# A change to a kernel

A Trainium2 kernel in Tile. Each change is traced through the code before it is run; then its result is given, and at the end why.

## The inputs

From the reference program:

~~~python
D_MODEL = 1024
BATCH = 1
SEQ = 256
DEPTH = 1
ATTN_HEADS = 8
HEAD_DIM = D_MODEL // 16
ATTN_WIDTH = ATTN_HEADS * HEAD_DIM
ROPE_DIM = HEAD_DIM // 4
ROPE_THETA = 500000.0
MOBA_BLOCK = 256
MOBA_TOP_K = 3
QUERY_CHUNK = 64
POOL_WINDOWS = (2, 4, 8, 16)
POOL_GROUPS = len(POOL_WINDOWS)
POOL_WIDTH = D_MODEL // 2
POOL_GROUP_DIM = POOL_WIDTH // POOL_GROUPS
N_BRANCHES = 2
IN_WIDTH = 3 * ATTN_WIDTH + POOL_WIDTH + N_BRANCHES * D_MODEL
D_FF = 2816
CONV_WIDTH = 3
EPS = 1e-6
NEG_INF = -1e30
MIX_WIDTH = D_MODEL
CONV_CH = MIX_WIDTH // 2
RWKV_CH = MIX_WIDTH - CONV_CH
RWKV_HEAD = 64
RWKV_HEADS = RWKV_CH // RWKV_HEAD
CONV_WIDTH_2 = 31
LORA_W = 64
LORA_A = 64
LORA_G = 128
RWKV_PROJ = 3 * RWKV_CH + LORA_W + LORA_A + LORA_G
IN_PROJ = 2 * CONV_CH + RWKV_PROJ
RWKV_SPLITS = [RWKV_CH, 2 * RWKV_CH, 3 * RWKV_CH, 3 * RWKV_CH + LORA_W, 3 * RWKV_CH + LORA_W + LORA_A]
PEER_HEADS = 8
PEER_NKEYS = 128
PEER_EXPERTS = PEER_NKEYS * PEER_NKEYS
PEER_DQ = 256
def setup_inputs(seed=0):
    out = dict(first_inputs(seed))
    for name, value in second_inputs(seed + 1).items():
        if name != "x":
            out[name + "_2"] = value
    return out
def setup_inputs(seed=0):
    import zlib
    import numpy as np
    out = dict(_drawn_inputs(seed))
    spreads = {}
    factors = {'norm_mix_g': 4.576,
     'b_gate': 2.944,
     'q_norm_g': 8.0,
     'k_norm_g': 8.0,
     'norm_ffn_g': 3.805,
     'conv_b': 3.99,
     'ada_b_2': 3.942,
     'norm_mix_g_2': 7.234,
     'conv_dw_b_2': 64.0,
     'conv_ln_w_2': 64.0,
     'conv_ln_b_2': 64.0,
     'rwkv_w2_2': 35.688,
     'rwkv_a0_2': 5.326,
     'rwkv_k_k_2': 41.128,
     'rwkv_k_a_2': 5.36,
     'rwkv_gn_w_2': 64.0,
     'rwkv_gn_b_2': 64.0,
     'norm_ffn_g_2': 64.0,
     'final_g_2': 8.066,
     'conv_dw_w_2': 4.813,
     'rwkv_w0_2': 7.643,
     'peer_w_q_2': 8.0,
     'peer_sub_keys_2': 8.0,
     'peer_u_2': 8.0,
     'peer_v_2': 8.0}
    for name, (base, spread) in spreads.items():
        noise = np.random.default_rng([zlib.crc32(name.encode()), seed]).standard_normal(out[name].shape)
        drawn = base * np.exp(spread * noise) if base else spread * noise
        out[name] = __import__('jax').numpy.asarray(drawn.astype(out[name].dtype))
    for name, factor in factors.items():
        out[name] = (out[name] * factor).astype(out[name].dtype)
    return out
~~~

## The kernel

This version passes the check below. Parts that the changes do not touch are left out, as marked.

~~~python
from contextlib import ExitStack
import numpy as np
import concourse.bass as bass
import concourse.tile as tile
from concourse import mybir
F32 = mybir.dt.float32
F32R = mybir.dt.float32r
BF16 = mybir.dt.bfloat16
U32 = mybir.dt.uint32
AF = mybir.ActivationFunctionType
OP = mybir.AluOpType
AX = mybir.AxisListType
PSUM = bass.MemoryType.PSUM
T = 256
D = 1024
KD = 8
# ... lines 17 to 23 stand in the diff
    ("conv_dw_w_2", 124), ("conv_dw_b_2", 4), ("conv_ln_w_2", 4), ("conv_ln_b_2", 4),
    ("rwkv_mu_2", 14), ("rwkv_w0_2", 4), ("rwkv_a0_2", 4), ("rwkv_k_k_2", 4),
    ("rwkv_k_a_2", 4), ("rwkv_r_k_2", 4), ("rwkv_gn_w_2", 4), ("rwkv_gn_b_2", 4),
# ... lines 27 to 33 left out
def shape_constants():
# ... lines 35 to 37 left out
    def put(name, a):
        a = np.asarray(a, np.float32).reshape(128, -1)
        out.append((name, a))
# ... lines 41 to 43 left out
    put("ones64", (p[:, None] // 64 == p[None, :] // 64))
    put("causal", np.where(p[None, :] <= p[:, None], 0.0, NEG))
    put("id64", (p[:, None] % 64 == c[None, :]))
    strict = (p[:, None] % 64) < c[None, :]
    put("strict", strict)
    incl = (p[:, None] % 64) <= c[None, :]
# ... lines 50 to 58 stand in the diff
    cs, sn = np.cos(ang), np.sin(ang)
    put("rot_c", np.concatenate([cs, cs], 1).reshape(2, 128, 16).transpose(1, 0, 2))
    put("rot_s", np.concatenate([-sn, sn], 1).reshape(2, 128, 16).transpose(1, 0, 2))
    t = np.arange(16)
    cnt = np.stack([1.0 / np.minimum(t + 1, w) for w in (2, 4, 8, 16)]).reshape(1, -1)
    put("count", np.broadcast_to(cnt, (128, 64)))
    put("reset", np.broadcast_to((np.arange(T) % C != 0)[None, :], (128, T)))
    return out
CONSTS = shape_constants()
COFF, _n = {}, 0
for _name, _a in CONSTS:
    COFF[_name] = (_n, _a.shape[1])
# ... lines 71 to 78 stand in the diff
def blocks(w):
    w = np.asarray(w)
    kt, nt = w.shape[0] // 128, w.shape[1] // 128
    b = w.reshape(kt, 128, nt, 128).transpose(2, 0, 1, 3).reshape(-1, 16, 128, 128)
    return b.transpose(0, 2, 1, 3)
class Kern:
    def __init__(self, ctx, tc, a, out, stop=None, dbg=None):
        self.tc, self.nc, self.a, self.out = tc, tc.nc, a, out
        self.stop, self.dbg = stop, dbg or {}
        e = ctx.enter_context
        self.cp = e(tc.tile_pool(name="const", bufs=1))
        self.wp = e(tc.tile_pool(name="weights", bufs=1))
# ... lines 91 to 94 left out
        self.raw, self.ahead = [], []
        self.src = self.sources()
        self.due, self.n_due, self.now = [], 0, 0.0
        self.turn = {}
        self.second = False
        self.extra = None
    def c(self, name):
        o, n = COFF[name]
        return self.keep[:, o:o + n] if o < 256 else self.cst[:, o - 256:o - 256 + n]
    def v(self, name, i=None, n=1):
        o, w = VOFF[name]
        return self.vec[:, o:o + w] if i is None else self.vec[:, o + i:o + i + n]
    def split(self, hi, lo, src):
        self.nc.scalar.copy(hi, src)
        self.nc.vector.tensor_sub(lo, src, hi.bitcast(F32))
# ... lines 110 to 113 left out
    def fetch(self):
        src = next(self.src, None)
        if src is None:
            return
        raw = self.slot("raw", RAW, [128, 2048], F32)
# ... lines 119 to 121 left out
    def slot(self, tag, bufs, shape, dt):
        more = self.extra[tag] if self.extra else 0
# ... lines 124 to 127 left out
        return self.extra["pool"].tile(shape, dt, tag=tag, name=tag, bufs=more)
    def unit(self):
        depth = AHEAD + (self.extra["whi"] if self.extra else 0)
        while len(self.ahead) < depth:
# ... lines 132 to 135 left out
            raw, u = self.raw.pop(0)
# ... lines 137 to 144 left out
    def at(self, delay, f):
        self.n_due += 1
        self.due.append((self.now + delay, self.n_due, f))
# ... lines 148 to 157 left out
    def flow(self, steps, then=None):
        d = next(steps, None)
        if d is not None:
            self.at(d, lambda: self.flow(steps, then))
        elif then:
            then()
    def mm3(self, out, w, x, start, stop):
        mm = self.nc.tensor.matmul
# ... lines 166 to 171 left out
    def linear(self, xs, out):
        n, k = len(xs), 0
        while k < n:
# ... lines 175 to 178 left out
            self.mm3(out, w, xs[k:k + m], k == 0, k + m == n)
            self.pos += m
            k += m
            self.tick(m / 8)
# ... lines 183 to 193 stand in the diff
            for tt in range(2):
                self.nc.tensor.matmul(ps[:, tt:tt + 1], sq[:, tt * 128:tt * 128 + 128], self.mean,
                                      start=k == tt == 0, stop=k == KD - 1, skip_group_check=True)
        self.at(delay, f)
# ... lines 198 to 203 left out
        for tt in range(2):
# ... lines 205 to 208 left out
        self.nc.scalar.activation(out, src, AF.Sqrt, bias=self.eps[:src.shape[0], e:e + 1])
        self.nc.vector.reciprocal(out, out)
    def save(self, name, t):
        if name in self.dbg:
            self.nc.sync.dma_start(self.dbg[name], t)
    def run(self):
# ... lines 215 to 217 left out
        self.u3 = [cp.tile([128, KD, T], F32R, name=n) for n in ("u3hi", "u3lo")]
# ... lines 219 to 224 left out
        with ExitStack() as s:
            cp2 = s.enter_context(tc.tile_pool(name="const2", bufs=1))
            self.cst = cp2.tile([128, NCONST - 256], F32, name="cst")
            self.vec = cp2.tile([128, NVEC], F32, name="vec")
            self.x = cp2.tile([128, KD, T], F32, name="x")
            self.rstd2 = cp2.tile([128, 2], F32, name="rstd2")
            nc.scalar.dma_start(self.vec, self.a["vecs"])
            for k in range(0, KD, 2):
                nc.sync.dma_start(self.x[:, k:k + 2], self.a["x"][:, k:k + 2])
# ... lines 234 to 240 stand in the diff
            self.save("mod", self.mod)
            if self.stop == 1:
                return
            with ExitStack() as s2:
                self.ps = s2.enter_context(tc.tile_pool(name="ps2", bufs=1, space=PSUM))
                self.act = s2.enter_context(tc.tile_pool(name="act2", bufs=1))
                self.block2(self.rstd2)
# ... lines 248 to 260 stand in the diff
    def ada_begin(self):
        nc = self.nc
        cb = self.act.tile([128, D], F32, name="cb")
        nc.scalar.dma_start(cb, bass.AP(tensor=self.a["c_2"].tensor, offset=self.a["c_2"].offset,
                                        ap=[[0, 128], [1, D]]))
        nc.scalar.activation(cb, cb, AF.Silu)
        mraw = self.act.tile([128, 48], F32, name="mraw")
        def step(m):
            def f():
                w = self.act.tile([128, D], F32, tag="ada", name="ada", bufs=3)
                nc.gpsimd.dma_start(w, self.a["ada_w_2"][m])
                junk = self.act.tile([128, D], F32, tag="junk", name="junk", bufs=1)
                nc.vector.scalar_tensor_tensor(junk, w, 1.0, cb, op0=OP.mult, op1=OP.mult,
                                               accum_out=mraw[:, m:m + 1])
                if m == 47:
                    nc.vector.tensor_add(self.mod, mraw, self.v("ada_b_2"))
# ... lines 277 to 284 left out
    def block1(self):
# ... lines 286 to 290 left out
        for i, n in enumerate(("q_norm_g", "k_norm_g")):
            src = self.a[n]
# ... lines 293 to 306 left out
    def attention(self, gq):
# ... lines 308 to 312 left out
        for g in range(3):
            ps = [self.mm_bank() for _ in range(2)]
# ... lines 315 to 347 left out
                rb = act.tile([128, 8, 16], F32, tag="rb", name="rb", bufs=2)
# ... lines 349 to 380 left out
            S = act.tile([128, 384], F32, tag="S", name="S", bufs=3)
# ... lines 382 to 394 left out
                nc.tensor.transpose(pP[:, i * 128:(i + 1) * 128], keep[h][:, i * 128:(i + 1) * 128], self.c("ident"))
# ... lines 396 to 414 left out
        rb = act.tile([128, T], F32, name="rbc")
# ... lines 416 to 430 left out
                nx = act.tile([128, 16 + T], F32, tag="ps", name="pacc", bufs=4)
# ... lines 432 to 440 left out
            def f(g=g, cur=cur):
                pm = self.mm_bank("sm")[:, :T]
                nc.tensor.matmul(pm, wpl[:, g], cur[:, 16:], start=True, stop=True)
                sc = self.v("pool_scale", g)
                nc.scalar.activation(phi[:, g], pm, AF.Copy, scale=sc)
                nc.vector.scalar_tensor_tensor(plo[:, g], pm, sc, phi[:, g].bitcast(F32),
                                               op0=OP.mult, op1=OP.subtract)
# ... lines 448 to 456 left out
    def branches(self, act):
# ... lines 458 to 460 left out
        for m in range(KD):
            pa = self.mm_bank()[:, :T]
            pb = self.mm_bank()[:, :T]
# ... lines 464 to 473 left out
        for m in range(KD):
            ps = self.mm_bank()[:, :T]
# ... lines 476 to 479 left out
    def ffn(self, act):
# ... lines 481 to 484 left out
        rb = act.tile([128, T], F32, name="frb")
        for ft in range(22):
            ps = self.mm_bank().rearrange("p (a t) -> p a t", a=2)
# ... lines 488 to 508 left out
        for m in range(KD):
            if m == 4:
                self.extra = None
            ps = self.mm_bank()[:, :T]
# ... lines 513 to 519 left out
        nc.vector.tensor_copy(self.rstd2, self.rms_end())
    def modulated(self, rstd, gs, sh, hi, lo):
# ... lines 522 to 534 stand in the diff
                for b, h in ((0, sw), (1, 1 - sw)):
                    f(2 * b + i, slice(64 * h, 64 * h + 64), b, i)
    def block2(self, rstd):
        nc, act, x = self.nc, self.act, self.x
        self.second = True
        mod = self.mod.rearrange("p (a b) -> p a b", a=6)
        gs = act.tile([128, 2, KD], F32, name="gs")
        for i, n in ((0, "norm_mix_g_2"), (1, "norm_ffn_g_2")):
            nc.vector.scalar_tensor_tensor(gs[:, i], mod[:, 3 * i + 1], 1.0, self.v(n), op0=OP.add, op1=OP.mult)
        hi, lo = self.u3
        ux = self.modulated(rstd, gs[:, 0], mod[:, 0], hi, lo)
        nmu = act.tile([128, 14], F32, name="nmu")
        nc.vector.tensor_scalar(nmu, self.v("rwkv_mu_2"), -1.0, 1.0, op0=OP.mult, op1=OP.add)
        nka = act.tile([128, 4], F32, name="nka")
# ... lines 549 to 575 stand in the diff
                nc.vector.tensor_tensor(self.cy[:, m, 30:], ps, cb.pop(m), op=OP.mult)
                if m in TAPS_ACT:
                    if m % 2:
                        self.at(.5, lambda m=m: self.flow(self.taps_act(m - 1), self.taps_done))
# ... lines 580 to 596 stand in the diff
                self.rms_begin()
            for m in range(KD):
                ps = self.mm_bank("mm", 2)[:, :T]
                while not half and self.taps:
                    self.tick(.5)
                self.linear(self.yx[4 * half:4 * half + 4], ps)
                nc.vector.scalar_tensor_tensor(x[:, m], ps, mod[:, 2, m:m + 1], x[:, m], op0=OP.mult, op1=OP.add)
                if half:
                    self.rms_add(x[:, m], m)
        self.tick(0, True)
# ... lines 607 to 613 stand in the diff
        yield .5
        for m in range(4):
            ch = slice(m * 128, m * 128 + 128)
            p = self.two_banks()
            nc.tensor.matmul(p[:, 0, :T], lora[0:64, 0, ch], wl, start=True, stop=True)
            nc.tensor.matmul(p[:, 1, :T], lora[64:128, 0, ch], al, start=True, stop=True)
            nc.scalar.activation(sg[:, m], p[:, 0, :T], AF.Sigmoid, bias=self.v("rwkv_w0_2", m))
            nc.scalar.activation(av[:, m], p[:, 1, :T], AF.Sigmoid, bias=self.v("rwkv_a0_2", m))
            nc.vector.tensor_tensor_scan(Ls[:, m], self.c("reset"), sg[:, m], 0.0, op0=OP.mult, op1=OP.add)
# ... lines 623 to 814 stand in the diff
        nc.vector.tensor_reduce(sm[:, 0], Y, axis=AX.X, op=OP.add)
        nc.vector.tensor_scalar(sm[:, 0], sm[:, 0], 1.0 / C, None, op0=OP.mult)
        nc.vector.tensor_tensor(Y, Y, bc(sm[:, 0]), op=OP.subtract)
        nc.scalar.activation(q, Y, AF.Square, scale=0.125)
        yield .25
        nc.vector.tensor_reduce(sm[:, 1], q, axis=AX.X, op=OP.add)
# ... lines 821 to 835 stand in the diff
    def taps_dve(self, m):
        nc = self.nc
        self.tap0(m)
        for j in range(30):
            nc.vector.scalar_tensor_tensor(self.cacc[:, m], self.cy[:, m, j:j + T], self.v("conv_dw_w_2", j * 4 + m),
                                           self.cacc[:, m], op0=OP.mult, op1=OP.add)
            if j % 2:
                yield .5
    def taps_act(self, m):
# ... lines 845 to 847 left out
        for j in range(30):
            t = self.act.tile([128, 2, T], F32, tag="ct", name="ct", bufs=2)
            for i in range(2):
                nc.scalar.activation(t[:, i], self.cy[:, m + i, j:j + T], AF.Copy,
                                     scale=self.v("conv_dw_w_2", j * 4 + m + i))
# ... lines 853 to 860 left out
    def conv_norm(self):
        nc, act, acc = self.nc, self.act, self.cacc
        yhi, ylo = self.u3
# ... lines 864 to 866 left out
        sq = self.cy[:, :, 0:T]
# ... lines 868 to 875 left out
        nc.scalar.activation(rs, pv, AF.Sqrt, scale=2.0, bias=self.eps[:, 2:3])
        nc.vector.reciprocal(rs, rs)
        for m in range(4):
# ... lines 879 to 882 left out
            yield .25
        self.taps = 0
        self.save("yc", acc)
    def peer(self, s):
        tc, nc = self.tc, self.nc
# ... lines 888 to 893 stand in the diff
        acc = [ps.tile([128, 512], F32, name=f"acc{i}") for i in range(4)]
        ir, jr = (pp.tile([128, T], BF16, name=n) for n in ("ir", "jr"))
        gb = [pp.tile([128, T], BF16, name=f"gb{n}") for n in range(3)]
        HJ = 64
        H = [None, None]
        H[0] = e(tc.tile_pool(name="h0", bufs=1)).tile([128, HJ, T], F32, name="H0")
        gp = e(tc.tile_pool(name="gp", bufs=1))
        mm = nc.tensor.matmul
# ... lines 902 to 907 left out
        def down(half):
            for i in range(HJ // 2):
                wh, wl = ((self.u3[n].rearrange("p (a b) t -> p a b t", b=2))[:, i % 4] for n in range(2))
                src = H[half][:, 2 * i:2 * i + 2]
# ... lines 912 to 921 left out
        def spread(half, g):
            io, t8 = self.c("iota"), slice(g * 8, g * 8 + 8)
            A = gp.tile([128, 8, 128], BF16, tag="A", name="A", bufs=2)
# ... lines 925 to 930 left out
            for n in range(3):
                G = gp.tile([128, 8, HJ], BF16, tag=f"G{n}", name="G", bufs=2)
# ... lines 933 to 944 left out
            def f(g):
                if held:
                    gated(half, g - 1, *held.pop())
                if g < T // 8:
                    held.append(spread(half, g))
            return [lambda g=g: f(g) for g in range(T // 8 + 1)]
        with ExitStack() as sk:
            tk = sk.enter_context(tc.tile_pool(name="topk", bufs=1))
# ... lines 953 to 956 left out
            sc = tk.tile([128, 2, 16, 128], F32, name="sc")
# ... lines 958 to 972 left out
        H[1] = e(tc.tile_pool(name="h1", bufs=1)).tile([128, HJ, T], F32, name="H1")
# ... lines 974 to 988 left out
        xt, y = (old[:, n * 2048:(n + 1) * 2048].rearrange("p (a d) -> p a d", a=2) for n in range(2))
        gt, fg = old[:, 4096:5120], old[:, 5120:6144]
        nc.scalar.dma_start(xt, self.xd)
        nc.scalar.dma_start(fg, bass.AP(tensor=self.a["final_g_2"].tensor, offset=self.a["final_g_2"].offset,
                                        ap=[[0, 128], [1, D]]))
# ... lines 994 to 1001 left out
        for tt in range(2):
# ... lines 1003 to 1026 left out
            tv = tk.tile([128, 8, 2, 16], F32, tag="tv", name="tv", bufs=1)
            ti = tk.tile([128, 8, 2, 16], U32, tag="ti", name="ti", bufs=1)
            tf = tk.tile([128, 8, 2, 16], F32, tag="tf", name="tf", bufs=1)
            bv = tk.tile([128, 8, 16], F32, tag="bv", name="bv", bufs=1)
# ... lines 1031 to 1059 left out
                nc.tensor.transpose(p[:, 0:128], g, self.c("ident"))
# ... lines 1061 to 1067 left out
                def f():
                    n = tk.tile([128, 8, 16], U32, tag="n", name="n", bufs=1)
                    nf = tk.tile([128, 8, 16], F32, tag="nf", name="nf", bufs=1)
                    if p2 == 0:
                        v.tensor_scalar(n, bi, 4, None, op0=OP.logical_shift_right)
                    else:
                        v.tensor_scalar(n, bi, 15, None, op0=OP.bitwise_and)
                    v.tensor_copy(nf, n)
                    q = tk.tile([128, 8, 16, 16], F32, tag="cand", name="q", bufs=2)
                    flat = q.rearrange("p h k a -> p (h k) a")
                    v.tensor_tensor(flat, nf.rearrange("p h k -> p (h k)")[:, :, None].to_broadcast([128, 128, 16]),
                                    io16[:, None, :].to_broadcast([128, 128, 16]), op=OP.is_equal)
                    nc.gpsimd.tensor_tensor(q, q, tf[:, :, p2][:, :, None, :].to_broadcast([128, 8, 16, 16]), op=OP.mult)
                    v.tensor_reduce(nf, q, axis=AX.X, op=OP.add)
                    p = grp()
                    nc.tensor.transpose(p[:, 0:128], nf, self.c("ident"))
                    nc.scalar.copy(dst[:, tt * 128:(tt + 1) * 128], p[:, 0:128])
# ... lines 1085 to 1087 left out
        for tt in range(2):
# ... lines 1089 to 1136 left out
~~~

## The check

Each version is built for the chip and then run in the instruction-level simulator with its race detector on. The run must end, and the outputs must be finite and agree with the reference within bounds. A version can fail by a data race, a semaphore race, a deadlock, NaN or inf, wrong values, a read of memory that it has not written, or a refusal by the build. The simulator fills memory that was never written with NaN and refuses most reads of bytes that still belong to an earlier tile. Tile gives a tile its slot at its first write; tiles of one tag take their slots in the order in which the code first writes them, while other ready work may be reordered; a deadlock over slots is found when the kernel is built.

## Change 1, to the kernel above

~~~diff
--- before.py
+++ after.py
@@ -17,7 +17,7 @@
 EPS = 1e-6
 C = 64
 NEG = -1e30
-RAW, AHEAD = 3, 3
+RAW, AHEAD = 2, 3
 VECS = [
     ("norm_mix_g", 8), ("b_gate", 16), ("pool_scale", 4), ("norm_ffn_g", 8),
     ("conv_w", 132), ("conv_b", 44), ("ada_b_2", 48), ("norm_mix_g_2", 8),
@@ -50,9 +50,11 @@
     put("nincl", -1.0 * incl)
     put("strict2", strict)
     put("incl", incl)
-    for lv in range(6):
-        b, t = 1 << lv, p[:, None] % 64
-        put(f"lvt{lv}", (c[None, :] // b % 2 == 1) & (t // b == c[None, :] // b - 1))
+    put("lvt0", (c[None, :] % 2 == 1) & (p[:, None] % 64 == c[None, :] - 1))
+    same = p[:, None] // 64 == p[None, :] // 64
+    for lv in range(1, 6):
+        b, s, t = 1 << lv, p[:, None] % 64, p[None, :] % 64
+        put(f"lvb{lv}", same & (t // b % 2 == 1) & (s // b == t // b - 1))
     put("pick", p[:, None] // 64 == np.arange(2)[None, :])
     inv = np.float32(500000.0) ** (-np.arange(8, dtype=np.float32) / np.float32(8))
     ang = np.arange(T, dtype=np.float32)[:, None] * inv.astype(np.float32)[None, :]
@@ -71,8 +73,8 @@
     _n += _a.shape[1]
 NCONST = _n
 PROJ = [("b", 0), ("a", 0), ("b", 1), ("a", 1), ("l", 12), ("l", 13),
-        ("k", 4), ("k", 5), ("k", 6), ("k", 7), ("r", 0), ("r", 1), ("r", 2), ("r", 3),
-        ("b", 2), ("a", 2), ("b", 3), ("a", 3), ("v", 8), ("v", 9), ("v", 10), ("v", 11)]
+        ("k", 4), ("k", 5), ("k", 6), ("k", 7), ("b", 2), ("a", 2), ("r", 0), ("r", 1), ("r", 2), ("r", 3),
+        ("b", 3), ("a", 3), ("v", 8), ("v", 9), ("v", 10), ("v", 11)]
 TAPS_ACT = (0, 1)
 def vec_cols(a):
     return np.asarray(a).reshape(-1, 128).T
@@ -183,11 +185,11 @@
     def mm_bank(self, tag="mm", bufs=4):
         return self.ps.tile([128, 512], F32, tag=tag, name=tag, bufs=bufs)
     def small(self):
-        return self.two_banks()[:, 0] if self.second else self.mm_bank("sm")
+        return self.mm_bank("sm")
     def rms_begin(self):
         self.rms_ps = self.small()[:, 0:2]
     def rms_add(self, x, k, delay=1):
-        sq = self.act.tile([128, T], F32, tag="sq", name="sq", bufs=3)
+        sq = self.act.tile([128, T], F32, tag="t256", name="sq", bufs=4 if self.second else 2)
         self.nc.scalar.activation(sq, x, AF.Square)
         ps = self.rms_ps
         def f():
@@ -234,7 +236,7 @@
             with ExitStack() as s1:
                 self.ps = s1.enter_context(tc.tile_pool(name="ps1", bufs=1, space=PSUM))
                 more = s1.enter_context(tc.tile_pool(name="weights2", bufs=1))
-                self.extra = {"pool": more, "raw": 1, "whi": 2, "wlo": 2}
+                self.extra = {"pool": more, "raw": 2, "whi": 2, "wlo": 2}
                 self.act = s1.enter_context(tc.tile_pool(name="act1", bufs=1))
                 self.block1()
             self.save("x1", self.x)
@@ -248,13 +250,14 @@
                 self.save("x2", self.x)
                 if self.stop == 2:
                     return
-                xt = self.kr.rearrange("p a b c d -> p (a b c d)").rearrange("p (t d) -> p t d", t=2)
+                xt = self.kr.rearrange("p a b c -> p (a b c)").rearrange("p (t d) -> p t d", t=2)
                 for tt in range(2):
-                    pt = self.two_banks()
-                    for m in range(KD):
-                        nc.tensor.transpose(pt[:, m // 4, (m % 4) * 128:(m % 4) * 128 + 128],
-                                            self.x[:, m, tt * 128:(tt + 1) * 128], self.c("ident"))
-                    nc.scalar.copy(xt[:, tt], pt)
+                    for g in range(2):
+                        pt = self.mm_bank("sm")
+                        for i in range(4):
+                            nc.tensor.transpose(pt[:, i * 128:(i + 1) * 128],
+                                                self.x[:, 4 * g + i, tt * 128:(tt + 1) * 128], self.c("ident"))
+                        nc.scalar.copy(xt[:, tt, g * 512:(g + 1) * 512], pt)
                 nc.sync.dma_start(self.xd, xt)
         with ExitStack() as s:
             self.peer(s)
@@ -522,13 +525,13 @@
         nc = self.nc
         rstd = self.spread(rstd)
         for k in range(KD):
-            y = self.act.tile([128, T], F32, tag="ny", name="ny", bufs=2)
+            y = self.act.tile([128, T], F32, tag="t256", name="ny", bufs=4)
             nc.vector.tensor_mul(y, self.x[:, k], rstd)
             nc.scalar.activation(y, y, AF.Identity, scale=gs[:, k:k + 1], bias=sh[:, k:k + 1])
             self.split(hi[:, k], lo[:, k], y)
         return [(hi[:, k], lo[:, k]) for k in range(KD)]
     def two_banks(self):
-        return self.ps.tile([128, 2, 512], F32, tag="two", name="two", bufs=3)
+        return self.ps.tile([128, 2, 512], F32, tag="two", name="two", bufs=1)
     def quads(self, f):
         for sw in range(2):
             for i in range(2):
@@ -549,27 +552,32 @@
         nc.vector.tensor_scalar(nka, self.v("rwkv_k_a_2"), -1.0, 1.0, op0=OP.mult, op1=OP.add)
         self.nka = nka
         big = [128, 4, T]
-        tiles = {n: act.tile(big, F32, name=n) for n in ("sg", "av", "gg", "Ls", "eL", "eN", "kp")}
-        self.__dict__.update(tiles)
-        self.xs = act.tile([128, 14, T], F32, name="xs")
-        self.kr = act.tile([128, 4, 4, 2, C], F32, name="kr")
-        self.QB = act.tile([128, 4, 4, 2 * C], F32, name="QB")
-        self.QE = act.tile([128, 4, 4, 2 * C], F32, name="QE")
-        self.WW = act.tile([128, 4, 2, 2, 2 * C], F32, name="WW")
+        for n in ("sg", "av", "gg", "Ls", "eL", "eN", "kp", "vs"):
+            setattr(self, n, act.tile(big, F32, name=n))
+        self.kr = act.tile([128, 4, 2, T], F32, name="kr")
+        self.lr = act.tile([128, 2, T], F32, name="lr")
+        self.beb = [act.tile([128, 4, 128], F32, name=f"beb{i}") for i in range(2)]
+        self.etb = act.tile([128, 4, 128], F32, name="etb")
+        self.QE = act.tile([128, 4, 2, 128], F32, name="QE")
+        self.QB = act.tile([128, 4, 4, 128], F32, name="QB")
+        self.XW = act.tile([128, 4, 4, 128], F32, name="XW")
+        self.tb = act.tile([128, 4, 4, 128], F32, name="tb")
+        for t in (*self.beb, self.XW, self.QB, self.etb, self.QE):
+            nc.gpsimd.memset(t, 0.0)
         self.lora = act.tile([128, 2, 512], F32, name="lora")
         nc.scalar.dma_start(self.lora, self.a["lora"])
         self.cy = act.tile([128, 4, 30 + T], F32, name="cvy")
         self.cacc = act.tile(big, F32, name="cvacc")
         nc.gpsimd.memset(self.cy[:, :, 0:30], 0.0)
         self.yx = [(hi[:, k], lo[:, k]) for k in range(KD)]
-        self.waiting = 5
+        self.waiting = 8
         self.taps = 4
         cb = {}
         for kind, m in PROJ:
             ps = self.mm_bank("mm", 2)[:, :T]
             self.linear(ux, ps)
             if kind == "b":
-                cb[m] = act.tile([128, T], F32, tag="cvb", name="cvb", bufs=2)
+                cb[m] = act.tile([128, T], F32, tag="t256", name="cvb", bufs=4)
                 nc.scalar.activation(cb[m], ps, AF.Sigmoid)
                 continue
             if kind == "a":
@@ -580,17 +588,19 @@
                 else:
                     self.at(.5, lambda m=m: self.flow(self.taps_dve(m), self.taps_done))
                 continue
-            nc.scalar.activation(self.xs[:, m], ps, AF.Copy, scale=nmu[:, m:m + 1])
-            nc.vector.scalar_tensor_tensor(self.xs[:, m, 1:], ps[:, :T - 1], self.v("rwkv_mu_2", m),
-                                           self.xs[:, m, 1:], op0=OP.mult, op1=OP.add)
+            dst = {"k": lambda: self.kr[:, m - 4, 0], "r": lambda: self.kr[:, m, 1], "v": lambda: self.vs[:, m - 8],
+                   "l": lambda: self.lr[:, m - 12]}[kind]()
+            nc.scalar.activation(dst, ps, AF.Copy, scale=nmu[:, m:m + 1])
+            nc.vector.scalar_tensor_tensor(dst[:, 1:], ps[:, :T - 1], self.v("rwkv_mu_2", m), dst[:, 1:],
+                                           op0=OP.mult, op1=OP.add)
             if m == 13:
                 self.at(.5, lambda: self.flow(self.low_rank()))
             elif kind == "k":
                 self.at(.5, lambda m=m - 4: self.key_norm(m))
             elif kind == "r":
-                self.at(1, lambda m=m: self.flow(self.heads(m), self.chunks_ready))
+                self.at(.5, lambda m=m: self.flow(self.heads(m), self.chunks_ready))
             elif kind == "v":
-                self.at(.5, lambda m=m - 8: self.flow(self.values2(m), self.chunks_ready if m == 3 else None))
+                self.at(.5, lambda m=m - 8: self.flow(self.values2(m), self.chunks_ready))
         for half in range(2):
             if half:
                 self.tick(0, True)
@@ -607,7 +617,7 @@
         self.modulated(self.rms_end(), gs[:, 1], mod[:, 3], hi, lo)
     def low_rank(self):
         nc, act = self.nc, self.act
-        wl, al, gl = self.xs[0:64, 12], self.xs[64:128, 12], self.xs[:, 13]
+        wl, al, gl = self.lr[0:64, 0], self.lr[64:128, 0], self.lr[:, 1]
         lora, sg, av, gg, Ls = self.lora, self.sg, self.av, self.gg, self.Ls
         nc.scalar.activation(wl, wl, AF.Tanh)
         nc.scalar.activation(gl, gl, AF.Sigmoid)
@@ -623,192 +633,221 @@
             nc.gpsimd.tensor_tensor(sg[:, m], Ls[:, m], sg[:, m], op=OP.subtract)
             yield .5
         E2 = float(np.exp(-0.5))
+        self.ends = act.tile([128, 4, 4], F32, name="ends")
         for m in range(0, 4, 2):
-            p = self.two_banks()
+            p = self.mm_bank("sm")
             for i in range(2):
-                nc.tensor.matmul(p[:, i, :T], lora[:, 1, (m + i) * 128:(m + i) * 128 + 128], gl, start=True, stop=True)
-            nc.scalar.copy(gg[:, m:m + 2], p[:, :, :T])
+                nc.tensor.matmul(p[:, i * T:i * T + T], lora[:, 1, (m + i) * 128:(m + i) * 128 + 128], gl,
+                                 start=True, stop=True)
+            nc.scalar.copy(gg[:, m:m + 2], p.rearrange("p (a t) -> p a t", a=2))
             for dst, src, sc in ((self.eL, Ls, -E2), (self.eN, Ls, E2), (sg, sg, -E2)):
                 nc.scalar.activation(dst[:, m:m + 2], src[:, m:m + 2], AF.Exp, scale=sc)
             yield .5
+        nc.vector.tensor_copy(self.ends, self.eL.rearrange("p m (c t) -> p m c t", c=4)[:, :, :, C - 1])
     def key_norm(self, m):
-        nc, act = self.nc, self.act
-        sq = act.tile([128, T], F32, tag="ksq", name="ksq", bufs=4)
-        nc.scalar.activation(sq, self.xs[:, 4 + m], AF.Square, scale=self.v("rwkv_k_k_2", m))
-        self.ksq = ([] if m == 0 else self.ksq) + [sq]
+        nc = self.nc
+        self.ksq = self.tb[:, 0:2].rearrange("p a c s -> p (a c s)").rearrange("p (m t) -> p m t", m=4)
+        nc.scalar.activation(self.ksq[:, m], self.kr[:, m, 0], AF.Square, scale=self.v("rwkv_k_k_2", m))
         if m == 3:
             self.at(.5, self.key_sums)
     def key_sums(self):
         nc, act = self.nc, self.act
         pn = self.small()[:, 0:16].rearrange("p (a h) -> p a h", a=2)
-        for m, sq in enumerate(self.ksq):
+        for m in range(4):
             for tt in range(2):
-                nc.tensor.matmul(pn[:, tt, 2 * m:2 * m + 2], sq[:, tt * 128:tt * 128 + 128], self.c("pick"),
+                nc.tensor.matmul(pn[:, tt, 2 * m:2 * m + 2], self.ksq[:, m, tt * 128:tt * 128 + 128], self.c("pick"),
                                  start=True, stop=True)
         rn = act.tile([128, 2, 8], F32, name="rn")
         nc.vector.tensor_scalar(rn, pn, 1e-24, None, op0=OP.max)
         nc.scalar.activation(rn, rn, AF.Sqrt)
         nc.vector.reciprocal(rn, rn)
-        rb = [self.QE[:, 2 + tt].rearrange("p c (a s) -> p (c a) s", a=2) for tt in range(2)]
+        rb = self.tb[:, 2:4].rearrange("p a c s -> p (a c s)").rearrange("p (a h s) -> p a h s", a=2, h=8)
         for tt in range(2):
-            nc.scalar.copy(rb[tt], rn[:, tt, :, None].to_broadcast([128, 8, C]))
-        def f():
-            p = self.two_banks().rearrange("p b (a t) -> p (b a) t", a=2)
-            for i in range(4):
+            nc.scalar.copy(rb[:, tt], rn[:, tt, :, None].to_broadcast([128, 8, C]))
+        self.at(.5, lambda: self.flow(self.key_scale(rb)))
+    def key_scale(self, rb):
+        nc = self.nc
+        for m in range(0, 4, 2):
+            p = self.mm_bank("sm").rearrange("p (a t) -> p a t", a=2)
+            for i in range(2):
                 for tt in range(2):
-                    nc.tensor.matmul(p[:, i, tt * 128:tt * 128 + 128],
-                                     rb[tt][:, 2 * i:2 * i + 2],
+                    nc.tensor.matmul(p[:, i, tt * 128:tt * 128 + 128], rb[:, tt, 2 * (m + i):2 * (m + i) + 2],
                                      self.c("ident"), start=True, stop=True)
-            for i in range(4):
-                kk = self.xs[:, 4 + i]
-                nc.vector.tensor_scalar(self.kp[:, i], self.av[:, i], self.v("rwkv_k_a_2", i), self.nka[:, i:i + 1],
+            for i in range(2):
+                n = m + i
+                kk = self.kr[:, n, 0]
+                nc.vector.tensor_scalar(self.kp[:, n], self.av[:, n], self.v("rwkv_k_a_2", n), self.nka[:, n:n + 1],
                                         op0=OP.mult, op1=OP.add)
-                nc.gpsimd.tensor_tensor(self.kp[:, i], self.kp[:, i], kk, op=OP.mult)
-                nc.vector.scalar_tensor_tensor(kk, kk, self.v("rwkv_k_k_2", i), p[:, i], op0=OP.mult, op1=OP.mult)
-        self.at(.5, f)
+                nc.gpsimd.tensor_tensor(self.kp[:, n], self.kp[:, n], kk, op=OP.mult)
+                nc.vector.scalar_tensor_tensor(kk, kk, self.v("rwkv_k_k_2", n), p[:, i], op0=OP.mult, op1=OP.mult)
+            yield .5
     def heads(self, m):
         nc, act = self.nc, self.act
         mm = nc.tensor.matmul
-        four = lambda t: t[:, m].rearrange("p (c t) -> p c t", c=4)
-        kk, kr = self.xs[:, 4 + m], self.kr[:, m]
-        be, et, eN = self.av[:, m], self.eN[:, m], self.eN[:, m]
-        nc.vector.tensor_tensor(kr[:, :, 0], kk.rearrange("p (c t) -> p c t", c=4), four(self.sg), op=OP.mult)
-        nc.vector.tensor_mul(be, kk, be)
-        nc.vector.tensor_mul(be, be, eN)
-        nc.vector.tensor_tensor(kr[:, :, 1], four(self.xs), four(self.eL), op=OP.mult)
-        nc.gpsimd.tensor_tensor(et, self.kp[:, m], eN, op=OP.mult)
+        half = [slice(0, 64), slice(64, 128)]
+        four = lambda t: t.rearrange("p (c t) -> p c t", c=4)
+        kr, av, eN, eL = self.kr[:, m], self.av[:, m], self.eN[:, m], self.eL[:, m]
+        beb, tb, XW, QB = self.beb[m % 2], self.tb[:, m], self.XW[:, m], self.QB[:, m]
+        W, Wt = four(self.lora.rearrange("p a s -> p (a s)")[:, m * T:m * T + T]), four(eL)
+        nc.vector.tensor_mul(av, kr[:, 0], av)
+        for i, h in enumerate(half):
+            nc.vector.tensor_tensor(beb[h, :, i * C:i * C + C], four(av)[h], four(eN)[h], op=OP.mult)
+        nc.vector.tensor_mul(kr[:, 0], kr[:, 0], self.sg[:, m])
+        bonus = act.tile([128, T], F32, tag="t256", name="bonus", bufs=4)
+        nc.vector.scalar_tensor_tensor(bonus, kr[:, 1], self.v("rwkv_r_k_2", m), self.kp[:, m], op0=OP.mult, op1=OP.mult)
+        nc.vector.tensor_mul(kr[:, 1], kr[:, 1], eL)
         yield 1
-        o = COFF["strict"][0] - 256
-        QB, QE = self.QB[:, m], self.QE[:, m]
-        for n, (src, dst) in enumerate(((be, QB), (et, QE))):
-            p = self.two_banks()
-            self.quads(lambda c, h, b, i: mm(p[h, b, i * 128:i * 128 + 128], src[h, c * C:c * C + C], kr[h, c],
-                                             start=True, stop=True))
-            mk = self.cst[:, o + 128 * n:o + 128 * n + 128]
-            nc.vector.tensor_tensor(dst, p[:, :, 0:256].rearrange("p b (u s) -> p b u s", u=2),
-                                    mk[:, None, None, :].to_broadcast([128, 2, 2, 128]), op=OP.mult)
-            if n == 0:
-                yield .5
-        AT = QB[:, :, 0:C]
-        id64 = self.c("id64")
-        W, Wt = (self.WW[:, m, :, n] for n in range(2))
-        cut = lambda w, c: w[:, c // 2, (c % 2) * C:(c % 2) * C + C]
-        by4 = lambda w: w.rearrange("p b (u s) -> p b u s", u=2)
-        b4 = lambda t: t[:, None, :].to_broadcast([128, 4, C])
-        b22 = lambda t: t[:, None, None, :].to_broadcast([128, 2, 2, C])
+        p = self.mm_bank("sm").rearrange("p (c k s) -> p c k s", c=4, k=2)
+        pt = self.mm_bank("sm").rearrange("p (c s) -> p c s", c=4)
+        pb = self.mm_bank("sm")[:, :T]
+        for c in range(4):
+            mm(p[:, c], beb[:, c], kr[:, :, c * C:c * C + C], start=True, stop=True)
+        AT = act.tile([128, 4, C], F32, tag="AT", name="AT", bufs=3)
+        b4 = lambda n: self.c(n)[:, None, :].to_broadcast([128, 4, C])
+        nc.vector.tensor_tensor(AT, p[:, :, 0], b4("strict"), op=OP.mult)
+        for c in range(4):
+            mm(pt[:, c], beb[:, c], self.c("ident"), start=True, stop=True)
+        nc.scalar.activation(tb, pt, AF.Copy, scale=-1.0)
+        for i, h in enumerate(half):
+            nc.vector.tensor_tensor(QB[h, :, i * C:i * C + C], p[h, :, 1], b4("nincl")[h], op=OP.mult)
+        mm(pb, self.c("ones64"), bonus, start=True, stop=True)
+        nc.scalar.copy(self.Ls[:, m], pb)
         def level(lv):
-            A = act.tile([128, 4, C], F32, tag="Alv", name="Alv", bufs=6)
-            nc.gpsimd.tensor_tensor(A, AT, b4(self.c(f"lvt{lv}")), op=OP.mult)
-            return A
-        A = level(0)
-        nc.gpsimd.tensor_tensor(by4(Wt), b22(id64), A.rearrange("p (b u) s -> p b u s", b=2), op=OP.subtract)
+            A = act.tile([128, 4, 2, C], F32, tag="Alv", name="Alv", bufs=4)
+            mk = self.c(f"lvb{lv}").rearrange("p (h s) -> p h s", h=2)
+            nc.gpsimd.tensor_tensor(A, AT[:, :, None, :].to_broadcast([128, 4, 2, C]),
+                                    mk[:, None].to_broadcast([128, 4, 2, C]), op=OP.mult)
+            return A.rearrange("p c h s -> p c (h s)")
+        nc.gpsimd.tensor_tensor(Wt, AT, b4("lvt0"), op=OP.mult)
+        nc.gpsimd.tensor_tensor(Wt, b4("id64"), Wt, op=OP.subtract)
         nxt = level(1)
+        flat = lambda t: t.rearrange("p c s -> p (c s)")
+        nc.vector.transpose(out=flat(W), in_=flat(Wt))
         yield 1
-        p = self.two_banks()
-        self.quads(lambda c, h, b, i: mm(p[h, b, i * C:i * C + C], A[h, c], id64[h], start=True, stop=True))
-        nc.vector.tensor_tensor(by4(W), b22(id64), by4(p[:, :, 0:2 * C]), op=OP.subtract)
         for lv in range(1, 6):
             A = nxt
             nxt = level(lv + 1) if lv < 5 else None
+            p = self.mm_bank("sm")[:, :T].rearrange("p (c s) -> p c s", c=4)
+            for c in range(4):
+                mm(p[:, c], A[:, c], W[:, c], start=True, stop=True)
+            for i, h in enumerate(half):
+                nc.scalar.copy(XW[h, :, i * C:i * C + C], p[h])
             yield .5
-            p = self.two_banks()
-            self.quads(lambda c, h, b, i: mm(p[h, b, i * C:i * C + C], A[h, c], cut(W, c)[h], start=True, stop=True))
-            X = act.tile([128, 4, C], F32, tag="X", name="X", bufs=4)
-            nc.scalar.copy(X.rearrange("p (b u) s -> p b (u s)", b=2), p[:, :, 0:2 * C])
+            p = self.mm_bank("sm")[:, :T].rearrange("p (c s) -> p c s", c=4)
+            for c in range(4):
+                mm(p[:, c], XW[:, c], Wt[:, c], start=True, stop=True)
+            if lv < 5:
+                nc.vector.tensor_tensor(Wt, Wt, p, op=OP.subtract)
+                nc.vector.transpose(out=flat(W), in_=flat(Wt))
+            else:
+                for i, h in enumerate(half):
+                    nc.vector.tensor_tensor(XW[h, :, i * C:i * C + C], Wt[h], p[h], op=OP.subtract)
             yield .5
-            p = self.two_banks()
-            o = 0 if lv < 5 else 1
-            if lv < 5:
-                self.quads(lambda c, h, b, i: mm(p[h, b, i * C:i * C + C], cut(Wt, c)[h], X[h, c], start=True, stop=True))
-            self.quads(lambda c, h, b, i: mm(p[h, b, 128 + i * C:128 + i * C + C], X[h, c], cut(Wt, c)[h],
-                                             start=True, stop=True))
-            both = self.WW[:, m].rearrange("p b n s -> p b (n s)")[:, :, o * 128:]
-            nc.vector.tensor_tensor(both, both, p[:, :, o * 128:256], op=OP.subtract)
-        for src, dst, sc in ((be, by4(W), -1.0), (et, by4(self.te(m)), 1.0)):
-            self.turned2(src, dst, sc)
-            yield .5
-    def te(self, m):
-        return self.lora.rearrange("p a (b s) -> p (a b) s", b=4)[:, 2 * m:2 * m + 2]
-    def turned2(self, src, dst, sc):
+    def values2(self, m):
         nc = self.nc
+        mm = nc.tensor.matmul
+        half = [slice(0, 64), slice(64, 128)]
+        four = lambda t: t.rearrange("p (c t) -> p c t", c=4)
+        v, kp, P2, gg = self.vs[:, m], self.kp[:, m], self.Ls[:, m], self.gg[:, m]
+        kr, etb, QE = self.kr[:, m], self.etb, self.QE
+        for i, h in enumerate(half):
+            nc.gpsimd.tensor_tensor(etb[h, :, i * C:i * C + C], four(kp)[h], four(self.eN[:, m])[h], op=OP.mult)
         p = self.two_banks()
         id64 = self.c("id64")
-        self.quads(lambda c, h, b, i: nc.tensor.matmul(p[h, b, i * C:i * C + C], src[h, c * C:c * C + C], id64[h],
-                                                       start=True, stop=True))
-        nc.scalar.activation(dst, p[:, :, 0:2 * C].rearrange("p b (u s) -> p b u s", u=2), AF.Copy, scale=sc)
-    def values2(self, m):
-        nc, act = self.nc, self.act
-        v, r, bv = self.xs[:, 8 + m], self.xs[:, m], self.Ls[:, m]
-        self.turned2(v, self.xs[:, 4 + m].rearrange("p (b u s) -> p b u s", b=2, u=2), 1.0)
-        t = act.tile([128, T], F32, tag="ksq", name="rk", bufs=4)
-        nc.vector.scalar_tensor_tensor(t, r, self.v("rwkv_r_k_2", m), self.kp[:, m], op0=OP.mult, op1=OP.mult)
+        self.quads(lambda c, h, b, i: mm(p[h, b, i * C:i * C + C], v[h, c * C:c * C + C], id64[h], start=True, stop=True))
+        tv = four(kp)
+        nc.scalar.copy(kp.rearrange("p (b s) -> p b s", b=2), p[:, :, 0:2 * C])
         yield .5
-        p = self.two_banks()[:, 0, :T]
-        nc.tensor.matmul(p, self.c("ones64"), t, start=True, stop=True)
-        nc.vector.tensor_tensor(bv, p, v, op=OP.mult)
-        nc.vector.tensor_scalar(bv, bv, self.v("rwkv_gn_b_2", m), None, op0=OP.add)
+        p = self.mm_bank("sm").rearrange("p (c k s) -> p c k s", c=4, k=2)
+        pt = self.mm_bank("sm").rearrange("p (c s) -> p c s", c=4)
+        for c in range(4):
+            mm(p[:, c], etb[:, c], kr[:, :, c * C:c * C + C], start=True, stop=True)
+        te = self.act.tile([128, 4, 128], F32, tag="te", name="te", bufs=1)
+        for c in range(4):
+            mm(pt[:, c], etb[:, c], self.c("ident"), start=True, stop=True)
+        nc.scalar.copy(te, pt)
+        o = COFF["strict2"][0] - 256
+        mk = self.cst[:, o:o + 128].rearrange("p (k s) -> p k s", k=2)[:, None].to_broadcast([128, 4, 2, C])
+        for i, h in enumerate(half):
+            nc.vector.tensor_tensor(QE[h, :, :, i * C:i * C + C], p[h], mk[h], op=OP.mult)
+        nc.vector.tensor_mul(P2, P2, v)
+        nc.vector.scalar_tensor_tensor(P2, P2, self.v("rwkv_gn_b_2", m), gg, op0=OP.add, op1=OP.mult)
+        nc.scalar.activation(gg, gg, AF.Copy, scale=self.v("rwkv_gn_w_2", m))
+        yield .5
+        p = self.mm_bank("sm").rearrange("p (k c s) -> p k c s", k=2, c=4)
+        pn = self.mm_bank("sm")[:, :T].rearrange("p (c s) -> p c s", c=4)
+        for c in range(4):
+            for k in range(2):
+                mm(p[:, k, c], QE[:, c, k], tv[:, c], start=True, stop=True)
+            mm(pn[:, c], te[:, c], tv[:, c], start=True, stop=True)
+        for dst, src in ((self.sg, p[:, 0]), (self.eN, p[:, 1]), (self.av, pn)):
+            nc.scalar.copy(four(dst[:, m]), src)
     def chunks_ready(self):
         self.waiting -= 1
         if self.waiting == 0:
             self.flow(self.chunks())
+    def queries(self, c):
+        t = self.act.tile([128, 2, 4, 2, C], F32, tag="krb", name="krb", bufs=2)
+        mk = self.c("ones64").rearrange("p (h s) -> p h s", h=2)[:, None].to_broadcast([128, 4, 2, C])
+        for k in range(2):
+            src = self.kr[:, :, k, c * C:c * C + C]
+            self.nc.gpsimd.tensor_tensor(t[:, k], src[:, :, None, :].to_broadcast([128, 4, 2, C]), mk, op=OP.mult)
+        return t.rearrange("p k m h s -> p k m (h s)")
     def chunks(self):
         nc, act = self.nc, self.act
         mm = nc.tensor.matmul
-        kr, QB, QE = self.kr, self.QB, self.QE
-        tv = self.xs[:, 4:8].rearrange("p m (c s) -> p m c s", c=4)
-        cut = lambda w, c: w[:, c // 2, (c % 2) * C:(c % 2) * C + C]
-        W = [self.WW[:, m, :, 0] for m in range(4)]
-        Wt = [self.WW[:, m, :, 1] for m in range(4)]
-        te = [self.te(m) for m in range(4)]
-        S = [act.tile([128, 4, C], F32, name=f"S{i}") for i in range(2)]
+        cut = lambda t, c: t[:, :, c * C:c * C + C]
+        S0 = q = None
         for c in range(4):
-            S0, S1 = S[c % 2], S[(c + 1) % 2]
-            def pair(f):
-                p = self.two_banks()
-                self.quads(lambda m, h, b, i: f(m, h, p[h, b, i * C:i * C + C]))
-                return p[:, :, 0:2 * C].rearrange("p b (u s) -> p b u s", u=2)
+            nq = self.queries(c + 1) if c < 3 else None
+            def bank():
+                return self.mm_bank("sm")[:, :T].rearrange("p (m s) -> p m s", m=4)
             def copy2(dst, p):
-                nc.scalar.copy(dst[:, 0:2], p[:, 0])
-                nc.vector.tensor_copy(dst[:, 2:4], p[:, 1])
-            def fg(m, h, p):
-                mm(p, QE[h, m, c, 0:C], tv[h, m, c], start=True, stop=not c)
-                if c:
-                    mm(p, kr[h, m, c, 0], S0[h, m], start=False, stop=True)
-            G = act.tile([128, 4, C], F32, tag="G", name="G", bufs=2)
-            copy2(G, pair(fg))
+                nc.scalar.copy(dst[:, 0:2], p[:, 0:2])
+                nc.vector.tensor_copy(dst[:, 2:4], p[:, 2:4])
+            G = cut(self.sg, c)
+            if c:
+                p = bank()
+                for m in range(4):
+                    mm(p[:, m], q[:, 0, m], S0[:, m], start=True, stop=True)
+                G = act.tile([128, 4, C], F32, tag="G", name="G", bufs=1)
+                nc.vector.tensor_tensor(G, p, cut(self.sg, c), op=OP.add)
+                yield .5
+            p = bank()
+            for m in range(4):
+                mm(p[:, m], self.XW[:, m, c], G[:, m], start=True, stop=True)
+            U = act.tile([128, 4, C], F32, tag="U", name="U", bufs=2)
+            copy2(U, p)
+            N = cut(self.av, c)
+            if 0 < c < 3:
+                N = act.tile([128, 4, C], F32, tag="N", name="N", bufs=1)
+                nc.gpsimd.tensor_tensor(N, S0, cut(self.av, c), op=OP.add)
             yield .5
-            U = act.tile([128, 4, C], F32, tag="U", name="U", bufs=2)
-            copy2(U, pair(lambda m, h, p: mm(p, cut(Wt[m], c)[h], G[h, m], start=True, stop=True)))
+            S1 = None
+            if c < 3:
+                p = bank()
+                for m in range(4):
+                    mm(p[:, m], self.tb[:, m, c], U[:, m], start=True, stop=True)
+                S1 = act.tile([128, 4, C], F32, tag="S", name="S", bufs=2)
+                nc.vector.tensor_tensor(S1, p, N, op=OP.add)
+                nc.vector.tensor_tensor(S1, S1, self.ends[:, :, c, None].to_broadcast([128, 4, C]), op=OP.mult)
+            def y(c=c, U=U, S0=S0, q=q, bank=bank):
+                p = bank()
+                for m in range(4):
+                    mm(p[:, m], self.QB[:, m, c], U[:, m], start=True, stop=not c)
+                    if c:
+                        mm(p[:, m], q[:, 1, m], S0[:, m], start=False, stop=True)
+                Y = act.tile([128, 4, C], F32, tag="Y", name="Y", bufs=2)
+                nc.vector.tensor_tensor(Y, p, cut(self.eN, c), op=OP.add)
+                self.flow(self.group_norm(c, Y))
+            self.at(.25 if c < 3 else 0, y)
+            S0, q = S1, nq
             yield .5
-            def fs(m, h, p):
-                mm(p, cut(te[m], c)[h], tv[h, m, c], start=True, stop=False)
-                mm(p, cut(W[m], c)[h], U[h, m], start=False, stop=True)
-            if c < 3:
-                p = pair(fs)
-                by2 = lambda t: t.rearrange("p (b u) s -> p b u s", b=2)
-                eC = self.eL[:, :, c * C + C - 1].rearrange("p (b u) -> p b u", b=2)[:, :, :, None]
-                eC = eC.to_broadcast([128, 2, 2, C])
-                if c:
-                    nc.vector.tensor_tensor(by2(S1), p, by2(S0), op=OP.add)
-                    nc.vector.tensor_tensor(by2(S1), by2(S1), eC, op=OP.mult)
-                else:
-                    nc.vector.tensor_tensor(by2(S1), p, eC, op=OP.mult)
-            def fy(m, h, p):
-                mm(p, QE[h, m, c, C:], tv[h, m, c], start=True, stop=False)
-                if c:
-                    mm(p, kr[h, m, c, 1], S0[h, m], start=False, stop=False)
-                mm(p, QB[h, m, c, C:], U[h, m], start=False, stop=True)
-            def y(c=c, fy=fy, pair=pair, copy2=copy2):
-                Y = act.tile([128, 4, C], F32, tag="Y", name="Y", bufs=2)
-                copy2(Y, pair(fy))
-                self.flow(self.group_norm(c, Y, pair))
-            self.at(.25 if c < 3 else 0, y)
-            yield .5
-    def group_norm(self, c, Y, pair):
+    def group_norm(self, c, Y):
         nc, act = self.nc, self.act
-        yr, (yhi, ylo) = self.sg, self.u3
+        yhi, ylo = self.u3
         ts = slice(c * C, c * C + C)
-        id64, gw = self.c("id64"), self.v("rwkv_gn_w_2")
+        id64 = self.c("id64")
         q = act.tile([128, 4, C], F32, tag="yq", name="yq", bufs=2)
         sm = act.tile([128, 2, 4], F32, tag="ysm", name="ysm", bufs=2)
         bc = lambda t: t[:, :, None].to_broadcast([128, 4, C])
@@ -821,15 +860,15 @@
         self.rsqrt(sm[:, 1], sm[:, 1], 3)
         nc.vector.tensor_tensor(Y, Y, bc(sm[:, 1]), op=OP.mult)
         yield .5
-        p = pair(lambda m, h, p: nc.tensor.matmul(p, Y[h, m], id64[h], start=True, stop=True))
-        by2 = lambda t: t[:, :, ts].rearrange("p (b u) s -> p b u s", b=2)
-        gw = gw.rearrange("p (b u) -> p b u", b=2)[:, :, :, None].to_broadcast([128, 2, 2, C])
-        nc.vector.tensor_tensor(by2(yr), p, gw, op=OP.mult)
-        nc.vector.tensor_tensor(yr[:, :, ts], yr[:, :, ts], self.Ls[:, :, ts], op=OP.add)
-        nc.vector.tensor_tensor(yr[:, :, ts], yr[:, :, ts], self.gg[:, :, ts], op=OP.mult)
-        self.split(yhi[:, 4:8, ts], ylo[:, 4:8, ts], yr[:, :, ts])
-        if c == 3:
-            self.save("yr", yr)
+        p = self.two_banks()
+        self.quads(lambda m, h, b, i: nc.tensor.matmul(p[h, b, i * C:i * C + C], Y[h, m], id64[h], start=True, stop=True))
+        by2 = lambda t: t.rearrange("p (b u) s -> p b u s", b=2)
+        nc.vector.tensor_tensor(by2(q), p[:, :, 0:2 * C].rearrange("p b (u s) -> p b u s", u=2),
+                                by2(self.gg[:, :, ts]), op=OP.mult)
+        nc.vector.tensor_tensor(q, q, self.Ls[:, :, ts], op=OP.add)
+        self.split(yhi[:, 4:8, ts], ylo[:, 4:8, ts], q)
+        if "yr" in self.dbg:
+            nc.sync.dma_start(self.dbg["yr"][:, :, ts], q)
     def tap0(self, m):
         self.nc.scalar.activation(self.cacc[:, m], self.cy[:, m, 30:], AF.Identity,
                                   scale=self.v("conv_dw_w_2", 30 * 4 + m), bias=self.v("conv_dw_b_2", m))
@@ -888,6 +927,8 @@
         e = s.enter_context
         ps = e(tc.tile_pool(name="ps3", bufs=1, space=PSUM))
         pp = e(tc.tile_pool(name="peer", bufs=1))
+        more = e(tc.tile_pool(name="weights3", bufs=1))
+        self.extra = {"pool": more, "raw": 1, "whi": 0, "wlo": 0}
         ux = [(self.u3[0][:, k], self.u3[1][:, k]) for k in range(KD)]
         uni = lambda n=512: ps.tile([128, 512], F32, tag="u", name="psu", bufs=2)[:, :n]
         grp = lambda: ps.tile([128, 512], F32, tag="g", name="psg", bufs=2)
~~~

### Trace

1. The hunks, in diff order.
- `RAW` goes from 3 to 2, so the base ring of `raw` slots loses 8192 bytes.
- The constants `lvt1`..`lvt5` (64 columns) become `lvb1`..`lvb5` (128 columns).
- `PROJ` moves `b2, a2` ahead of `r0`.
- `small()` becomes tag `sm`. `sq`, `ny`, `cvb` and `bonus` share tag `t256`.
- Block 1 extra `raw` goes from 1 to 2. The final transposes use `sm` banks and `kr` viewed in three dims. `two` goes from 3 to 1 slot.
- Block 2 drops `xs` and `WW` and adds `vs`, `lr`, `beb`, `etb`, `XW`, `tb`; `waiting` is 8.
- `low_rank`, `key_*`, `heads`, `values2`, `chunks` and `group_norm` are rewritten, with rings `AT` 3, `Alv` 4, `te` 1, `krb` 2, `G` 1, `N` 1, `S` 2.
- `peer` gains `weights3` with one `raw` slot.

2. PSUM in block 2. `mm` 2 + `sm` 4 + `two` 1×2 = 8 banks. The Trainium skill's PSUM page gives 8 banks per partition, so this fits exactly.

3. SBUF in block 2, per partition.
- Old fixed tiles: 28672 + 14336 + 4×8192 + 4096 + 4576 + 4096 = 88544. Old printed rings, without `ct` and `ysm`, which do not change: `sq` 3072, `ny` 2048, `cvb` 2048, `ksq` 4096, `Alv` 6144, `X` 4096, and `S,G,U,Y,yq` 10240. Total 120288.
- New fixed tiles: 32768 + 8192 + 2048 + 4096 + 2048 + 4096 + 3×8192 + 4096 + 4576 + 4096 = 90592. New rings, again without `ct` and `ysm`: 4096 + 3072 + 8192 + 2048 + 8192 + 1024 + 2048 + 1024 + 4×2048... counting `U,S,Y,yq` once each at 2048, the rings are 4096+3072+8192+2048+8192+1024+1024+8192+64 = 35904. Total 126496.
- Growth is 6208, plus 1280 for `cst`, minus 8192 for `raw`: a net of -704. Block 1 gains 1280 - 1024 = 256 bytes with raw slots unchanged in sum (2+2 against 3+1). Its full total cannot be formed.

4. Does `nc.vector.transpose` break a 64×64 transpose? The Trainium skill's VectorE page says the engine transposes only 32×32 blocks independently. `Wt` after level `lv` is nonzero only inside diagonal blocks of 2^(lv+1). The transposes run at level 0 and for `if lv < 5`, so the largest block is 32, lying on the diagonal at 32-aligned partitions and columns. Such a block transposes in place. Level 5 writes `XW` only. The values hold.

5. Block-diagonal operands. `beb`, `XW`, `QB`, `etb` and `QE` are zeroed by the loop `nc.gpsimd.memset(t, 0.0)`, and afterwards only diagonal parts `[h, ..., i*C:i*C+C]` are written. `tb` is not zeroed. It is first written through `ksq` and `rb`, and `nc.scalar.activation(tb, pt, ...)` later overwrites all 512 columns of each m. No unwritten byte is read.

6. Reuse of live buffers. Set time 0 at the end of projection `l13`; one projection advances time by 1, from `self.tick(m / 8)` over eight k-tiles. `r0` ends at 7 and `r3` at 10. `low_rank` starts at .5 and makes seven yields of .5, ending at 4. `key_norm(3)` runs at 4.5, `key_sums` at 5 and `key_scale` at 5.5 and 6. `heads(0)` starts at 7.5 and first writes `W` (in `lora`), `tb` and `Wt` (in `eL`) at 8.5. `ends` is copied from `eL` at 4. All older readers are traced first.

7. `etb`, `QE` and `te` in `values2`. Projection v(m) ends at 13+m. `etb` is written at 13.5+m and read at 14+m, then rewritten at 14.5+m. `QE` and `te` are written at 14+m and read at 14.5+m; the next write is at 15+m. These serial uses close. `waiting = 8` equals four `heads` plus four `values2`.

8. Is ring `AT` deep enough? `AT = act.tile([128, 4, C], F32, tag="AT", name="AT", bufs=3)` is written after the first `yield 1` of `heads`. Its readers are `Wt`, `level(1)`, and every `nxt = level(lv + 1) if lv < 5 else None`, the last being `level(5)` at lv = 4.
- heads(0): starts 7.5; `AT0` written and `level(1)` at 8.5; `level(2)` at 9.5; `level(3)` at 10.5; `level(4)` at 11.5; `level(5)` at 12.5.
- heads(1): `AT1` written at 9.5, last read 13.5.
- heads(2): `AT2` written at 10.5, last read 14.5.
- heads(3): starts at 10.5; `AT3` written and its `level(1)` at 11.5.
`AT3` therefore wants a fourth slot while `AT0` still has a reader traced at 12.5. The body of `tick` is left out. If it runs due work only at whole ticks and restarts delays there, `AT3` comes at 12 and `level(5)` of heads(0) at 16, so the overlap grows.

9. Can other ready work free `AT0`? The last reader of `AT0` is the GpSimd product `nc.gpsimd.tensor_tensor(A, AT[:, :, None, :]...)`, which is also the first write of a tile of tag `Alv`. If it could be moved ahead of heads(3), the slot would be freed. Tiles of one tag are first written in code order, however, and heads(3) first-writes its own `Alv` tile in `nxt = level(1)`, traced at 11.5, before 12.5. The dependencies are:
- `AT3`'s first write needs the slot of `AT0`, or of `AT1` or `AT2`, whose last readers are later still.
- That slot needs the `Alv` write of `level(5)` in heads(0).
- That write must follow the `Alv` write of `level(1)` in heads(3), by tag order.
- That write reads `AT3`.
The four links close a cycle. The earlier kernel had no such ring: `AT = QB[:, :, 0:C]` lay in a persistent tile per m.

10. Is `Alv` at 4 a second fault? Each chain holds one level between steps and allocates the next before the matmul that reads the current one. With four chains a fifth tile waits, but the matmul freeing a slot does not need the fifth tile, so it can run ahead. This closes by itself.

11. Remaining places. `t256` with 4 slots holds at most about two `bonus` tiles and one `cvb`. In `chunks`, each `start=True` group in a bank finishes before the next m starts, so the cleared written-bits cost nothing. `xt` views 4·2·256 = 2048 columns as 2×1024, which matches. In `peer`, raw slots are 2+1, the former 3; the middle of `slot` is left out.

12. Weighing. Masks, algebra, PSUM banks and in-place reuse hold on the printed lines. The one fault is the `AT` ring: four staggered chains each hold a tile for four time units at a spacing of one, with three slots, and the tag order of `Alv` removes the escape by reordering. It depends on trace order rather than run timing, so it should be met at build, before any value is computed. The remaining doubt is the unseen `tick`. The forecast is a slot deadlock.

Verdict before the run: it deadlocks (chance of passing: 14 in 100).

### Result

The version deadlocked.

~~~text
DeadlockException: Deadlock detected!
Tile krb_6249 (needed by I-6250, InstTensorTensor from kernel.py::794) is waiting for a slot of tag 'krb' (without tag= or offset=, a tile's tag is its name) of pool 'act2' (bufs=2); all of that tag's slots are held by krb_6134, krb_6170.
Tile AT_5488 (needed by I-5489, InstTensorTensor from kernel.py::707) is waiting for a slot of tag 'AT' (without tag= or offset=, a tile's tag is its name) of pool 'act2' (bufs=3); all of that tag's slots are held by AT_5210, AT_5292, AT_5383.
Tile two_5993 (needed by I-5994, InstMatmult from kernel.py::757) is waiting for a slot of tag 'two' (without tag= or offset=, a tile's tag is its name) of pool 'ps2' (bufs=1); all of that tag's slots are held by two_5875.
Tile whi_6435 (needed by I-6437, InstTensorCopy from kernel.py::110) is waiting for a slot of tag 'whi' (without tag= or offset=, a tile's tag is its name) of pool 'weights' (bufs=3); all of that tag's slots are held by whi_5813, whi_5940, whi_6390.
Tile raw_6534 (needed by I-6535, InstDMACopy from kernel.py::121) is waiting for a slot of tag 'raw' (without tag= or offset=, a tile's tag is its name) of pool 'weights' (bufs=2); all of that tag's slots are held by raw_6388, raw_6467.
If the tiles on a line above must be live at the same time, raise bufs= for their tag or give some of them another tag.
  line 1175, in kernel: build(nc, arrays)
  line 1168, in build: with tile.TileContext(nc) as tc, ExitStack() as ctx:
~~~

## Trying a fix

Steps 8 and 9 found this: AT_5488 is the tile of heads(3), and AT_5210, AT_5292 and AT_5383 are those of heads(0) to heads(2). The ring needs one slot per chain, hence four. The krb, two, whi and raw lines likely follow from the stopped chains.

~~~diff
--- before.py
+++ after.py
@@ -703,5 +703,5 @@
         for c in range(4):
             mm(p[:, c], beb[:, c], kr[:, :, c * C:c * C + C], start=True, stop=True)
-        AT = act.tile([128, 4, C], F32, tag="AT", name="AT", bufs=3)
+        AT = act.tile([128, 4, C], F32, tag="AT", name="AT", bufs=4)
         b4 = lambda n: self.c(n)[:, None, :].to_broadcast([128, 4, C])
         nc.vector.tensor_tensor(AT, p[:, :, 0], b4("strict"), op=OP.mult)
~~~

Only four AT tiles are ever made, so with four slots none waits and the link from AT to the Alv order is gone. The slot costs 1024 bytes per partition, which turns the net of -704 in step 3 into +320 against the earlier kernel. The full SBUF total cannot be formed, so space is one risk. The other is a fault hidden behind this one in values2 or chunks. Both look moderate. Chance of passing: 77 in 100.

The patched version passed the check.

The run confirms that a fourth slot ends the deadlock, with `Alv` still at 4, and that both risks in the forecast, space and a hidden fault, did not come about. It was not run on a chip. The patch cures the fault for the check and keeps every part of the change, at 1024 bytes per partition. That the other four waits followed from the stopped chains fits the pass.

## Why change 1 failed

The deciding rule is given with the check: tiles of one tag are first written in code order, so a ready write may not overtake an earlier tile of its own tag. The message does not name `Alv`, so that link rests on this rule. Before the change, each chain read `AT = QB[:, :, 0:C]` from a persistent tile, so this operand waited for no slot of a ring.

On a chip. The build stops while the instructions are being ordered, so no program exists and nothing reaches a chip.

The trace in hindsight. The forecast was right. Steps 8 and 9 decided it, and both hold.

Step 8 rested on the left-out body of `tick`, and checked two readings of it; the result settles that the overlap occurs. The `Alv` link of step 9 follows from the order rule, not from the message. Step 10 is borne out: the patched version leaves `Alv` at 4 and its allocation where it was, and it builds and passes. The SBUF total that step 3 could not form has room for the added slot. The "about two" `bonus` tiles in step 11 are an estimate, and its `peer` line met the left-out middle of `slot`.

To carry over. When a persistent tile becomes a ring inside staggered generators, count the chains alive between its first write and last read. Then check whether that last reader must first-write a tile of another tag behind a write that needs the waiting tile.
